# A change to a kernel

A Trainium2 kernel in raw Bass. Each change is traced through the code before it is run; then its result is given, and at the end why.

## The inputs

From the reference program:

~~~python
D_MODEL = 1024
BATCH = 1
SEQ = 256
DEPTH = 2
CTX_LEN = 256
GRID_W = 64
N_HEADS = 8
HEAD_DIM = 64
V_DIM = 2 * HEAD_DIM
QK_W = N_HEADS * 2 * HEAD_DIM
ATTN_WIDTH = N_HEADS * V_DIM
N_FGROUPS = 4
FGROUP_DIM = 128
FOURIER_WIDTH = N_FGROUPS * FGROUP_DIM
F_OFF = 2 * QK_W + ATTN_WIDTH
G_OFF = F_OFF + FOURIER_WIDTH
IN_WIDTH = G_OFF + 2 * D_MODEL
D_FF = 2816
AXIS_DIM = HEAD_DIM // 2
ROPE_BASE = 10000.0
Q_BLOCK = 128
N_MOD = 9
EPS = 1e-6
DEPTH_2 = 1
HEAD_DIM_A = 64
WIDTH_A = D_MODEL // 2
N_HEADS_A = WIDTH_A // HEAD_DIM_A
HEAD_DIM_B = 64
WIDTH_B = D_MODEL // 2
N_HEADS_B = WIDTH_B // HEAD_DIM_B
CONV_K = 5
CHUNK = 64
N_DIR = 2
N_GROUPS = 4
EXPERTS_PER_GROUP = 8
N_EXPERTS = N_GROUPS * EXPERTS_PER_GROUP
TOP_K = 2
D_EXPERT = D_MODEL // 4
N_MOD_2 = 6
NEG_INF = -1e30
SPLIT_WIDTHS = (3 * WIDTH_A, WIDTH_A, 2 * N_DIR * N_HEADS_A,
                2 * WIDTH_B, WIDTH_B, WIDTH_B, 2 * N_DIR * N_HEADS_B, 2 * D_MODEL)
D_IN = sum(SPLIT_WIDTHS)
def setup_inputs(seed=0):
    out = dict(first_inputs(seed))
    for name, value in second_inputs(seed + 1).items():
        if name != "x":
            out[name + "_2"] = value
    return out
def setup_inputs(seed=0):
    import zlib
    import numpy as np
    out = dict(_drawn_inputs(seed))
    spreads = {}
    factors = {'b_mod': 3.855,
     'b_gate': 8.0,
     'lam_params': 3.078,
     'subln_g': 2.938,
     'ada_b_2': 4.746,
     'norm_mix_g_2': 8.0,
     'norm_ffn_g_2': 8.0,
     'gdn_norm_g_2': 8.0,
     'mlstm_i_bias_2': 64.0,
     'mlstm_f_bias_2': 3.054,
     'mlstm_norm_g_2': 64.0,
     'final_norm_g_2': 8.107}
    for name, (base, spread) in spreads.items():
        noise = np.random.default_rng([zlib.crc32(name.encode()), seed]).standard_normal(out[name].shape)
        drawn = base * np.exp(spread * noise) if base else spread * noise
        out[name] = __import__('jax').numpy.asarray(drawn.astype(out[name].dtype))
    for name, factor in factors.items():
        out[name] = (out[name] * factor).astype(out[name].dtype)
    return out
~~~

## The kernel

This version passes the check below. Parts that the changes do not touch are left out, as marked.

~~~python
import itertools
import math
from contextlib import ExitStack
import numpy as np
import concourse.bass as bass
from concourse import mybir
ALU = mybir.AluOpType
ACT = mybir.ActivationFunctionType
AX = mybir.AxisListType
F32 = mybir.dt.float32
F32R = mybir.dt.float32r
D = 1024
# ... lines 13 to 43 left out
    for half, pos in ((0, t // 64), (1, t % 64)):
# ... lines 45 to 62 left out
    for dr in range(2):
# ... lines 64 to 95 left out
    def take(self, *event):
        b = self.i
        self.i = (b + 1) % len(self.tiles)
        old, self.held[b] = self.held[b], event
        self.book[(self.name,) + event] = b
        return self.tiles[b], old
    def of(self, *event):
        return self.tiles[self.known[(self.name,) + event] if self.known else 0]
# ... lines 104 to 106 left out
    def inc(self, *event, by=1):
        self.n += by
        if event:
            self.mark(*event)
        return self.sem, by
# ... lines 112 to 122 left out
    def take(self, n):
        new, self.steps = self.steps[:n], self.steps[n:]
        return new
# ... lines 126 to 131 left out
def ffn_units(l, f):
    out = []
    for half in range(2):
        c = 0
        for m in (1, 1, 2, 2, 2, 2, 1) if (l, f, half) == (0, 0, 0) else (2, 2, 2, 2, 2, 1):
            load = ("fin", l, f, half * 11 + c, m)
            for q in range(m):
                for x in range(2):
                    out.append((("in", l, f, half, c + q, x), load, (q, x), (q, x) == (0, 0), (q, x) == (m - 1, 1)))
            c += m
        for j2 in range(4):
            load = ("fout", l, f, half, j2)
            for q in range(2):
                for part in range(2):
                    out.append((("out", l, f, half, 2 * j2 + q, part), load, (q, part), (q, part) == (0, 0),
                                (q, part) == (1, 1)))
    return out
def mix_units(l, kind):
    out = []
    if kind == "in":
        loads = [("win", l, c * 512, 512) for c in (2, 3, 0, 1)] + [("winv", l, 2048 + c * 512, 512) for c in range(2)] \
            + [("win", l, 3072, 512)]
        for load in loads:
            for q in range(4):
                out.append(((kind, l, len(out)), load, q, q == 0, q == 3))
        return out
    def unit(load, q, n):
        out.append(((kind, l, len(out)), load, q, q == 0, q == n - 1))
# ... lines 160 to 191 left out
def load_order():
    out = [("wmodk", ch) for ch in FIRST_CHUNKS[0:2]]
    def feeder(units, ahead):
        units = list(units)
        def get():
            while units and get.n < get.i + ahead + 1:
                u = units.pop(0)
                get.n += 1
                if u[3]:
                    out.append(u[1])
# ... lines 202 to 204 left out
    def ffn(l, f):
# ... lines 206 to 209 left out
        for half in range(2):
            for p in range(11):
                get()
                if (l, f, half, p) == (0, 0, 0, 0):
                    out.insert(len(out) - 1, ("wmodk", FIRST_CHUNKS[2]))
                    out.append(("wmodk", FIRST_CHUNKS[3]))
# ... lines 216 to 240 left out
    out.append(("gates2",))
    out.extend(("win2", o, 512) for o in (512, 0, 1024))
    out.append(("router",))
# ... lines 244 to 251 left out
    slot, before, turn, held = {}, {}, 0, {}
# ... lines 253 to 260 left out
        before[load] = held.get(slot[load])
        held[slot[load]] = load
    return slot, before
def interleave(gens, window, apart=0):
    gens, live, turns = iter(gens), [], apart
    while True:
        turns += 1
        while len(live) < window and (turns > apart or not live):
# ... lines 269 to 272 left out
            live.append(g)
# ... lines 274 to 282 left out
def program(nc, ws, cols_d, c0_d, c1_d, c2_d, c3_d, eup_d, edn_d, out_d, known):
    with ExitStack() as ctx:
        book = {}
        def sb(name, shape):
# ... lines 287 to 292 left out
        def at(*event):
            name, value = known[event] if known else ("columns_in", 1)
            return sems[name], value
# ... lines 296 to 306 left out
        sums = tally("psum_sum_done")
# ... lines 308 to 316 left out
        X = sb("X", [128, 8, 512])
        wr = [sb(f"wr{i}", [128, SLOTW]) for i in range(SLOTS)]
        arena = (nc.sbuf_base + 31) // 32 * 32
        U = sb("U", [128, 8, 512])
        BIG = sb("BIG", [128, 24576])
        CA = sb("CA", [128, 2048])
        extra_ids = ctx.enter_context(nc.sbuf_tensor("extra_ids", [128, 48], mybir.dt.uint32))
        CC = sb("CC", [128, NC0])
        K = sb("K", [128, NCOL])
        M = sb("M", [128, 2, 2, 72])
        M2 = sb("M2", [128, 48])
        SC = sb("SC", [128, 3, 8])
        AB = sb("AB", [128, 2, 8])
        GT = sb("GT", [128, 2, 8])
        rs_at = (nc.sbuf_base + 31) // 32 * 32
        RS = sb("RS", [128, 512])
        st = sb("st", [128, 64])
        eps = sb("eps", [128, 1])
        acc_at = (nc.sbuf_base + 31) // 32 * 32
        ACC = sb("acc", [128, 1024])
        acc = [ACC[:, 0:512], ACC[:, 512:1024]]
        ROT = sb("rot", [128, 2048])
# ... lines 339 to 344 left out
        psum = Ring(ps_tiles, book, known, "psum")
# ... lines 346 to 365 left out
        FS = [(over(f"fh{i}", o, [128, 1024]), over(f"fl{i}", o + 1024, [128, 1024]))
              for i, o in enumerate((23552, 25600, 0, 2048))]
# ... lines 368 to 433 left out
        def products(e, out, pairs, first, last):
            for n, (l, r) in enumerate(pairs):
# ... lines 436 to 533 left out
        def act_begin(e):
            e.wait_ge(*at("columns"))
            for i, k in enumerate(("c", "cx", "c2")):
                e.activation(SC[:, i, :], col(k), ACT.Silu).then_inc(*act.inc())
            act.mark("silu c")
            act_log_exp(e)
# ... lines 540 to 545 left out
        def act_first_norm(e, name, segs, shift, sp):
            act_inverse_root(e, name, "load", 512)
            def norm(k):
                u = u_tiles.of("u", name, k)
                e.wait_ge(*at("scaled", name, k))
                for c, (lo, hi) in enumerate(segs):
# ... lines 552 to 558 left out
            for k in range(4):
                norm(k)
# ... lines 561 to 563 left out
            for k in range(4, 8):
                norm(k)
# ... lines 566 to 613 left out
        root, rinv = st[:, 48:52], st[:, 52:56]
# ... lines 615 to 664 left out
        def dve_gains(e, segs, gain, scale, ks=slice(0, 8)):
# ... lines 666 to 908 left out
        def dve_add_x(e, name, j, b, gate, segs):
            for c, (lo, hi) in enumerate(segs):
# ... lines 911 to 929 left out
        def pe_ffn(e, l, f, prev, segs, nb_free):
# ... lines 931 to 939 left out
            for p in range(2):
                for x in range(2):
                    first.append(sp.use() + psum.take("gated", name, 0, p, x))
# ... lines 943 to 977 left out
            for half in range(2):
# ... lines 979 to 990 left out
                for j in range(8 - len(held)):
# ... lines 992 to 994 left out
                    for part, (k0, k1) in enumerate(((0, 8), (8, 11))):
# ... lines 996 to 1022 left out
        def act_ffn(e, l, f, prev, segs, last_gain=None):
# ... lines 1024 to 1038 left out
            for half in range(2):
# ... lines 1040 to 1052 left out
                if half:
                    act_log_exp(e)
# ... lines 1055 to 1124 left out
        FL = [nc.alloc_sbuf_tensor_at(f"FL{g}", [128, 512], F32R, offset=o)
              for g, o in enumerate((acc_at, acc_at + 2048, rs_at, arena + 4 * 28672))]
# ... lines 1127 to 1146 left out
        def gate_splits(l):
            jobs = mix_jobs(l)
            last = len(jobs) - 1
            done = [max(n for n, (h, s) in enumerate(jobs) if h == head) for head in (3, 5)]
# ... lines 1151 to 1154 left out
        def pe_mixer(e, l, prev, nb_free):
# ... lines 1156 to 1235 left out
            def dft(i, part):
# ... lines 1237 to 1247 left out
                else:
                    r = rot.of("dft2", l, s, g)
                    e.wait_ge(*at("f1", l, s, g))
                    for x, (table, lo, hi) in enumerate(((cs, 0, 129), (ss, 129, 256))):
# ... lines 1252 to 1284 left out
            for j in range(8):
                gate_tile(j, 1)
                for h in HEADS_AT.get(j, ()):
                    b, old = psum.take("head root", l, h)
# ... lines 1289 to 1334 left out
        def act_mixer(e, l, prev):
# ... lines 1336 to 1346 left out
            for n, qk in enumerate((1, 0)):
# ... lines 1348 to 1369 left out
            act_log_exp(e)
# ... lines 1371 to 1396 left out
            def head_root(h):
                q = rot.of("head scaled", l, h)
                e.wait_ge(*at("head sum", l, h))
                e.activation(q[:, 0:T], psum.of("head root", l, h)[:, 0:T], ACT.Ln, scale=1.0 / 128, bias=eps[:, :]).then_inc(
                    *act.inc("head root", l, h))
# ... lines 1402 to 1448 left out
            def gate(j, x):
                g, old = rot.take("merged", l, j) if x == 0 else rot.take("side", l, j)
                if old:
                    e.wait_ge(*at(*old))
                e.wait_ge(*at(*units[(GATE_L, GATE_F)[x](j)][0], "used"))
                b = psum.of("gate", l, j, x) if (j, x) != (0, 1) else NB
                e.activation(g[:, 0:T], b[:, 0:T], ACT.Sigmoid, bias=col(f"bg{l}", 8 * x + j, 1)).then_inc(
                    *act.inc("gate", l, j, x))
            for j in range(8):
                later = HEADS_AT[j] if j in HEADS_AT and j else ()
                if later:
                    act_log_exp(e)
# ... lines 1461 to 1473 left out
            act_log_exp(e)
# ... lines 1475 to 1493 left out
        def dve_mixer(e, l, prev, add):
# ... lines 1495 to 1534 left out
            for n, (h, s) in enumerate(jobs):
# ... lines 1536 to 1596 left out
                e.tensor_tensor(ga[:, 0:T], ga[:, 0:T], SIDE[:, j, 0:T], ALU.add).then_inc(*dve.inc("both", l, j))
# ... lines 1598 to 1657 left out
        SB = BIG[:, cross_at:cross_at + 4096].rearrange("p (s x) -> p s x", s=4)
        hbT = BIG[:, inv_at + 2304:inv_at + 3328].rearrange("p (f t) -> p f t", t=256)
# ... lines 1660 to 1663 left out
        vau = vtok.rearrange("p t (h e) -> p t h e", e=128)
# ... lines 1665 to 1673 left out
        UGH, UGL = [over(n, 4096 * (u_slot - 4) + 2048 * i, [128, 8, 256]) for i, n in enumerate(("UGH", "UGL"))]
        OAH, OAL = over("OAH", 4096, [128, 4, 256]), over("OAL", 4096 + oa_at, [128, 4, 256])
        late_low = [over(f"late{i}", 4096 * (i - 4), [128, 4096]) for i in range(4)]
        late_sets = [over(f"lh{i}", 4096 + o, [128, 1024])
                     for i, o in enumerate([cross_at + 1024 * x for x in range(4)] + [uv_at + 1024, inv_at, inv_at + 1024, 1024])]
# ... lines 1679 to 1700 left out
        def act_late_high(e, n):
            u = late_units[n]
            e.wait_ge(*at("loaded", late_load(u)))
            for free in late_free(n):
                e.wait_ge(*at(*free))
            e.copy(late_parts(u)[0], late_tile(weights(late_load(u)), u)).then_inc(*hi_done.inc("high", u))
        def dve_late_low(e, n):
            u = late_units[n]
            h, l = late_parts(u)
            e.wait_ge(*at("high", u))
            e.tensor_tensor(l, late_tile(weights(late_load(u)), u), h.bitcast(F32), ALU.subtract).then_inc(*low_done.inc("low", u))
# ... lines 1712 to 1732 left out
        tail_rot = Ring(rot_tiles, book, known, "tail rot", ("intra b", 7))
# ... lines 1734 to 1829 left out
        def pe_cols(e, tag, rows, ready):
            for x in ready:
                e.wait_ge(*at(*x))
            for tt in range(2):
# ... lines 1834 to 1836 left out
                for i, r in enumerate(rows):
# ... lines 1838 to 1844 left out
        def row_all(e, out, parts, dr, h, first=False, last=True):
# ... lines 1846 to 1890 left out
        def dve_pair_masks(e):
            for par in range(2):
                e.tensor_reduce(parity[:, par:par + 1], ident[0:64, par:64:2], AX.X, ALU.add).then_inc(*dve.inc())
# ... lines 1894 to 1896 left out
        def pe_ends(e, tag):
# ... lines 1898 to 1901 left out
            for par in range(2):
                i = e.matmul(b[64 * par:64 * par + 64, 0:32], parity[:, par:par + 1].to_broadcast([64, 64]),
# ... lines 1904 to 1908 left out
        def dve_softplus(e, tag, dst, src, tmp):
            e.scalar_tensor_tensor(out=tmp, in0=src, scalar=-1.0, in1=src, op0=ALU.mult, op1=ALU.min).then_inc(
                *dve.inc("neg abs", tag))
# ... lines 1912 to 1916 left out
        def act_softplus(e, tag, tmp):
            e.wait_ge(*at("neg abs", tag))
# ... lines 1919 to 1949 left out
        def pe_gdn_rows(e):
# ... lines 1951 to 1954 left out
            for tt in range(2):
                for x, r in enumerate((BC, LK)):
# ... lines 1957 to 1997 left out
        def pe_blocks(e, h):
            f, pp = idx(h)
# ... lines 2000 to 2012 left out
            for tt in range(2):
                tk = slice(tt * 128, tt * 128 + 128)
                i = e.matmul(b[:, tk], kf[pp, f, tk], kf[pp, f, tk], start=True, stop=True, skip_group_check=True)
# ... lines 2016 to 2080 left out
        def pe_chunks(e, h):
            f, pp = idx(h)
# ... lines 2083 to 2095 left out
            for tt in range(2):
                tk = slice(tt * 128, tt * 128 + 128)
                e.matmul(b[:, tk], kf[pp, f, tk], kf[pp, f, tk], start=True, stop=True, skip_group_check=True)
                i = e.matmul(b[:, 256 + tt * 128:384 + tt * 128], kf[pp, f, tk], qf[pp, f, tk], start=True, stop=True,
# ... lines 2100 to 2104 left out
        def dve_chunks(e, h):
            b = psum.of("products", h)
            e.wait_ge(*at("products sum", h))
            for x, (tag, to) in enumerate((("cross", CROSS), ("intra", intra))):
# ... lines 2109 to 2116 left out
        def dve_rhs(e, h):
# ... lines 2118 to 2120 left out
            for x, (src, o) in enumerate(((vtok, 64), (ktok, 0))):
# ... lines 2122 to 2146 left out
        def pe_solve_last(e, f):
# ... lines 2148 to 2154 left out
            z = [halves_of(rhs_rot.of("solved", f, par)) for par in range(2)]
            for a in range(4):
                for par in range(2):
                    h = 2 * f + par
                    e.matmul(b[:, par * 256 + a * 64:par * 256 + a * 64 + 64], INV[:, 4 * h + a, :], z[par][:, a, 0, :], start=True,
                             stop=True, skip_group_check=True)
            for a in range(4):
                for par in range(2):
                    h = 2 * f + par
                    i = e.matmul(b2[64 * par:64 * par + 64, a * 128:a * 128 + 128], z[par][:, a, 1, :], INV[:, 4 * h + a, :], start=True,
# ... lines 2165 to 2239 left out
        def pe_scan_a(e):
            for s in range(4):
                if s > 0:
                    for par in range(2):
                        b, old = psum.take("v new", s, par)
# ... lines 2245 to 2249 left out
                        for dr in range(2):
                            n, tt, pb = chunk_of(s, dr)
                            pp = slice(64 * par, 64 * par + 64)
                            for f in range(4):
                                i = e.matmul(b[pb, f * 64:f * 64 + 64], wT[pp, 2 * f + dr, 64 * n:64 * n + 64],
                                             SP[pp, s, (dr * 4 + f) * 64:(dr * 4 + f) * 64 + 64], start=True, stop=True,
                                             skip_group_check=True)
                        i.then_inc(*sums.inc("ws", s, par))
                yield
                if s < 3:
                    for dr in range(2):
# ... lines 2261 to 2266 left out
                        for h in range(8):
                            f, pp = idx(h)
                            i = e.matmul(b[pp, f * 64:f * 64 + 64], KD[s % 2][pb, h * 64:h * 64 + 64],
# ... lines 2270 to 2273 left out
        def dve_scan_a(e):
            for s in range(4):
                dve_kend(e, "gdn", s, CTE[:, :, 128:192])
                if s > 0:
                    for par in range(2):
                        e.wait_ge(*at("ws", s, par))
                        for dr in range(2):
                            n, tt, pb = chunk_of(s, dr)
                            uh = uv[pb, dr, tt, :].rearrange("p (f r e) -> p f r e", r=2, e=64)[:, :, par, :]
                            e.tensor_tensor(uh, uh, psum.of("v new", s, par)[pb, 0:256].rearrange("p (f e) -> p f e", e=64),
                                            ALU.subtract).then_inc(*dve.inc())
                        dve.mark("v new", s, par)
# ... lines 2286 to 2336 left out
        def act_proj_b(e):
            for tt in range(2):
                e.wait_ge(*at("v proj b", tt))
                e.copy(vau[:, tt, :, 0:64], psum.of("v b", tt)[:, :].rearrange("p (h e) -> p h e", e=64)).then_inc(*act.inc("v b", tt))
                act_late_high(e, tt)
            for q in range(4):
                act_o_gate(e, q)
                if q % 2:
                    act_late_high(e, 2 + q // 2)
# ... lines 2346 to 2365 left out
        def pe_branch(e, j):
# ... lines 2367 to 2373 left out
            for k in range(4):
                if j == 0:
                    e.wait_ge(*at("mlstm out", k))
                i = e.matmul(b[:, 0:256], w[:, k, j * 128:j * 128 + 128], hbT[:, k, :], start=k == 0, stop=k == 3,
# ... lines 2378 to 2381 left out
        def pe_gate_a(e, j):
            pe_late_tile(e, "gate a", j)
            u = "branch pair", j // 2
            h, l = late_parts(u)
            cols = slice(128 * (j % 2), 128 * (j % 2) + 128)
            b, old = psum.take("branch", 0, j)
            if old:
                e.wait_ge(*at(*old))
            if j % 2 == 0:
                e.wait_ge(*at("low", u))
            for k in range(4):
                if j == 0:
                    e.wait_ge(*at("oa parts", k))
                i = products(e, b[:, 0:256], three(h[:, k, cols], l[:, k, cols], OAH[:, k, :], OAL[:, k, :]), k == 0, k == 3)
            i.then_inc(*sums.inc("branch proj", 0, j))
            if j % 2:
                sums.mark("branch pair", j // 2, "used")
            if j == 7:
                sums.mark("slot free", ("br2", 0))
        def act_gate_a(e, j):
            e.wait_ge(*at("gate a proj", j))
            e.activation(ym[:, j, :], psum.of("gate a", j)[:, 0:256], ACT.Sigmoid).then_inc(*act.inc("gate a", j))
        def dve_gate_a(e, j):
            e.wait_ge(*at("gate a", j))
            e.wait_ge(*at("branch proj", 0, j))
            e.tensor_tensor(ym[:, j, :], psum.of("branch", 0, j)[:, 0:256], ym[:, j, :], ALU.mult).then_inc(*dve.inc("branch", 0, j))
        def dve_proj_b(e):
            for tt in range(2):
                e.memset(vau[:, tt, :, 64:128], 1.0).then_inc(*dve.inc("v ones", tt))
                yield
            for n in range(2):
                dve_late_low(e, n)
# ... lines 2414 to 2511 left out
        def act_second(e, prev):
            act_norm_pair(e, "nmix", prev, m2[:, 0])
            act_log_exp(e)
# ... lines 2515 to 2520 left out
            for n in range(9):
# ... lines 2522 to 2528 left out
                if n == 5:
                    act_log_exp(e)
                    act_gdn_logs(e, 0)
                    act_to_tokens(e, "k a", ktok)
            act_log_exp(e)
# ... lines 2534 to 2551 left out
            for h in range(8):
# ... lines 2553 to 2558 left out
                if h == 3:
                    for n in (8, 10):
                        act_silu_square(e, n)
                    act_log_exp(e)
# ... lines 2563 to 2569 left out
            act_log_exp(e)
# ... lines 2571 to 2575 left out
            act_log_exp(e)
# ... lines 2577 to 2579 left out
        def dve_second(e, prev):
# ... lines 2581 to 2622 left out
            for n, _ in enumerate(dve_beside(e)):
# ... lines 2624 to 2648 left out
        def pe_gdn_out(e):
            pe_gate_b(e, 0)
            e.wait_ge(*at("scan a"))
            for f in range(4):
# ... lines 2653 to 2655 left out
                par_of = [(par, 2 * f + par, slice(64 * par, 64 * par + 64)) for par in range(2)]
                for tt in range(2):
                    for dr in range(2):
                        for par, h, pp in par_of:
                            e.matmul(b[pp, tt * 128:tt * 128 + 128], uv[:, dr, tt, h * 64:h * 64 + 64],
                                     intra[:, h, dr * 256 + tt * 128:dr * 256 + tt * 128 + 128], start=(tt == 0 and dr == 0),
                                     stop=False, skip_group_check=True)
                for dr in range(2):
                    for n in range(4):
# ... lines 2665 to 2668 left out
                        for par, h, pp in par_of:
                            i = e.matmul(b[pp, 64 * n:64 * n + 64], SP[pp, s, o:o + 64], qg[pp, 2 * f + dr, 64 * n:64 * n + 64],
# ... lines 2671 to 2673 left out
                b, old = psum.take("o root", f)
                if old:
                    e.wait_ge(*at(*old))
                e.wait_ge(*at("o square", f))
                e.matmul(b[:, 0:256], bones, heads_rot.of("gdn out", f)[:, 0:256], start=True, stop=True,
                         skip_group_check=True).then_inc(*sums.inc("o norm", f))
        def act_log_exp(e):
            e.preload_act_table_set("natural_log_exp_and_others")
        def act_gdn_out(e):
            act_gate_b(e, 0)
            for f in range(4):
                r, old = heads_rot.take("gdn out", f)
                if old:
                    e.wait_ge(*at(*old))
                e.wait_ge(*at("o", f))
                e.copy(oaT[:, f, :], psum.of("o square", f)[:, 0:256]).then_inc(*act.inc())
                e.wait_ge(*act.now())
                e.activation(r[:, 0:256], oaT[:, f, :], ACT.Square).then_inc(*act.inc("o square", f))
                e.wait_ge(*at("o norm", f))
                e.activation(r[:, 256:512], psum.of("o root", f)[:, 0:256], ACT.Ln, scale=1.0 / 64, bias=eps[:, :]).then_inc(*act.inc())
                e.wait_ge(*act.now())
                e.activation(r[:, 256:512], r[:, 256:512], ACT.Exp, scale=-0.5).then_inc(*act.inc("o root", f))
                act_gate_b(e, f + 1)
                act_late_high(e, 4 + f)
                if f:
                    act_oa_high(e, f - 1)
                if f == 2:
                    e.wait_ge(*at("o", 3))
                    act_pick(e, "qi", PICKB)
        def dve_gdn_out(e):
            dve_late_low(e, 2)
            for f in range(4):
                r = heads_rot.of("gdn out", f)
                e.wait_ge(*at("o root", f))
                e.scalar_tensor_tensor(out=oaT[:, f, :], in0=oaT[:, f, :], scalar=col("gdn"), in1=r[:, 256:512], op0=ALU.mult,
                                       op1=ALU.mult).then_inc(*dve.inc())
                e.wait_ge(*dve.now())
                if f == 0:
                    e.wait_ge(*at("z open"))
                e.tensor_tensor(oaT[:, f, :], oaT[:, f, :], zs[:, f, :], ALU.mult).then_inc(*dve.inc("gdn out", f))
                dve_late_low(e, 3 + f)
                if f > 1:
                    dve_oa_low(e, f - 2)
        def pe_mlstm(e):
            pe_to_tokens(e, "k b", kb, ("mlstm conv",))
            e.wait_ge(*at("end rows", "mlstm"))
            pe_cols(e, "mlstm", [RB[2], RB[6]], [("gates b",)])
            pe_pairs(e, "qi", PICKB, RH4, "b4")
            pe_ends(e, "mlstm")
            for h in range(8):
                f, pp = idx(h)
                b, old = psum.take("exp decay", "mlstm", h)
                if old:
                    e.wait_ge(*at(*old))
                if h == 0:
                    e.wait_ge(*at("row parts", "b7"))
                mask_all(e, b[:, :], NEGR, 2)
                for dr in range(2):
                    i = row_all(e, b[:, dr * 256:dr * 256 + 256], RH7, dr, h)
                i.then_inc(*sums.inc("decay", "mlstm", h))
                b, old = psum.take("intra b", h)
                if old:
                    e.wait_ge(*at(*old))
                for tt in range(2):
                    tk = slice(tt * 128, tt * 128 + 128)
                    i = e.matmul(b[:, tk], kb[pp, f, tk], qb[pp, f, tk], start=True, stop=True, skip_group_check=True)
                i.then_inc(*sums.inc("kq", "mlstm", h))
                if h in (1, 3, 5):
                    pe_gate_b(e, 5 + h // 2)
            for s in range(3):
                for dr in range(2):
                    n, tt, pb = chunk_of(s, dr)
                    b, old = psum.take("sb half", s + 1, dr)
                    if old:
                        e.wait_ge(*at(*old))
                    e.wait_ge(*at("kd", "mlstm", s))
                    for h in range(8):
                        f, pp = idx(h)
                        i = e.matmul(b[pp, f * 128:f * 128 + 128], KD[s % 2][pb, h * 64:h * 64 + 64], vau[pb, tt, h, :],
                                     start=True, stop=True, skip_group_check=True)
# ... lines 2754 to 2760 stand in the diff
                    e.wait_ge(*at(*old))
                if f == 0:
                    e.wait_ge(*at("row parts", "b5"))
# ... lines 2764 to 2792 stand in the diff
                    e.wait_ge(*at(*old))
                e.wait_ge(*at("h sum", f))
                e.matmul(b[:, 0:256], bones, hbT[:, f, :], start=True, stop=True, skip_group_check=True).then_inc(*sums.inc("mean", f))
                return b
            def variance(f, b):
                e.wait_ge(*at("b square", f))
# ... lines 2799 to 2807 stand in the diff
        def act_mlstm(e):
            act_to_tokens(e, "k b", ktok)
            act_oa_high(e, 3)
            act_cols(e, "mlstm", 2)
            e.wait_ge(*at("cols", "mlstm", 1))
            for h in range(8):
                r, old = decay_rot.take("intra b", h)
                if old:
                    e.wait_ge(*at(*old))
                e.wait_ge(*at("decay", "mlstm", h))
                b = psum.of("exp decay", "mlstm", h)
                for dr in range(2):
                    for tt in range(2):
                        o = dr * 256 + tt * 128
                        e.activation(r[:, o:o + 128], b[:, o:o + 128], ACT.Exp,
                                     bias=CTB[:, tt, 0, 32 * dr + h:32 * dr + h + 1]).then_inc(*act.inc())
                act.mark("exp decay", "mlstm", h)
                if h in (1, 3, 5):
                    act_gate_b(e, 5 + h // 2)
                if h % 2:
                    act_late_high(e, 8 + h // 2)
# ... lines 2829 to 2865 stand in the diff
            dve_oa_low(e, 3)
            dve_end_blocks(e, "mlstm", MP[:, 20:24])
            e.wait_ge(*at("cols", "mlstm", 1))
            for _ in dve_pairs(e, "qi", qg, qb):
                pass
            dve_ends(e, "mlstm")
            for s in range(2):
                dve_kend(e, "mlstm", s, CTB[:, :, 1, :])
            for h in range(8):
                r = decay_rot.of("intra b", h)
                e.wait_ge(*at("kq", "mlstm", h))
                e.wait_ge(*at("exp decay", "mlstm", h))
                e.tensor_tensor(intra[:, h, :].rearrange("p (d i) -> p d i", d=2),
                                psum.of("intra b", h)[:, 0:256].unsqueeze(1).to_broadcast([128, 2, 256]),
                                r[:, :].rearrange("p (d i) -> p d i", d=2), ALU.mult).then_inc(*dve.inc("intra b", h))
                if h in (2, 4, 6, 7):
                    dve_late_low(e, {2: 8, 4: 9, 6: 10, 7: 11}[h])
            e.memset(SB[:, 0, :], 0.0).then_inc(*dve.inc())
            e.wait_ge(*dve.now())
            for s in range(3):
                for dr in range(2):
                    n, tt, pb = chunk_of(s, dr)
                    e.tensor_tensor(SB[:, s + 1, dr * 512:dr * 512 + 512].rearrange("p (f e) -> p f e", e=128),
                                    SB[:, s, dr * 512:dr * 512 + 512].rearrange("p (f e) -> p f e", e=128),
                                    EX[:, dr * 4:dr * 4 + 4, n:n + 1].to_broadcast([128, 4, 128]), ALU.mult).then_inc(*dve.inc())
                    e.wait_ge(*dve.now())
                    e.wait_ge(*at("kv b", s, dr))
                    e.tensor_tensor(SB[:, s + 1, dr * 512:dr * 512 + 512], SB[:, s + 1, dr * 512:dr * 512 + 512],
                                    psum.of("sb half", s + 1, dr)[:, :], ALU.add).then_inc(*dve.inc("sb half", s + 1, dr))
                    e.wait_ge(*dve.now())
                if s == 0:
                    dve_kend(e, "mlstm", 2, CTB[:, :, 1, :])
                if s < 2:
                    dve_gate_a(e, s)
                for n in ((12,), (13, 14), (15,))[s]:
                    dve_late_low(e, n)
# ... lines 2902 to 2914 stand in the diff
                e.wait_ge(*at("mean", f))
                e.scalar_tensor_tensor(out=hbT[:, f, :], in0=psum.of("b root", f)[:, 0:256], scalar=-1.0 / 64, in1=hbT[:, f, :],
                                       op0=ALU.mult, op1=ALU.add).then_inc(*dve.inc("centred", f))
            def scale(f):
                r = tail_rot.of("b norm", f)
                e.wait_ge(*at("b root", f))
                e.scalar_tensor_tensor(out=hbT[:, f, :], in0=hbT[:, f, :], scalar=col("mln", f, 1), in1=r[:, 256:512],
# ... lines 2922 to 2940 stand in the diff
        router_w = weights(("router",)).rearrange("p (k n) -> p k n", k=8)
        router_terms = ACC[:, 600:888].rearrange("p (k n) -> p k n", k=8)
        router_shift, router_sum = ACC[:, 960:996], ACC[:, 888:924]
        row_logits = RS[0:36, 256:512]
        token_root = st[:, 60:62]
        ffn_shift = m2[:, 3]
        YH, YL = over("YH", 4096 + 12288, [128, 8, 256]), over("YL", 4096 + 14336, [128, 8, 256])
        out_sets = [tuple(over(f"{name}{i}", 4096 + o + 1024 * x, [128, 8, 128]) for x, name in enumerate(("oh", "ol")))
                    for i, o in enumerate((8192, 18432))]
        def out_weights(j):
            w = weights(("wout2", j // 4)).rearrange("p (x k n) -> p x k n", x=2, k=8)
            return w[:, j % 4 // 2, :, j % 2 * 128:j % 2 * 128 + 128]
        def act_out_high(e, j):
            if j % 4 == 0:
                e.wait_ge(*at("loaded", ("wout2", j // 4)))
            e.wait_ge(*(at("out 2", j - 2) if j >= 2 else at("mlstm out", 3)))
            e.copy(out_sets[j % 2][0][:, :, :], out_weights(j)).then_inc(*hi_done.inc("high", ("out 2", j)))
        def dve_out_low(e, j):
            h, l = out_sets[j % 2]
            e.wait_ge(*at("high", ("out 2", j)))
            e.tensor_tensor(l[:, :, :], out_weights(j), h[:, :, :].bitcast(F32), ALU.subtract).then_inc(
                *low_done.inc("low", ("out 2", j)))
            if j % 4 == 3:
                low_done.mark("slot free", ("wout2", j // 4))
        def pe_merge(e):
            for j in range(8):
                pe_branch(e, j)
            tail_psum.held[:] = psum.held[4:7]
            def out(j, ks):
                h, l = out_sets[j % 2]
                if ks[0] == 0:
                    b, old = tail_psum.take("x", "mix2", j)
                    if old:
                        e.wait_ge(*at(*old))
                    e.wait_ge(*at("low", ("out 2", j)))
                    out.bank = b
                for k in ks:
                    if j == 0:
                        e.wait_ge(*at("ym low", k))
                    i = products(e, out.bank[:, 0:256], three(h[:, k, :], l[:, k, :], YH[:, k, :], YL[:, k, :]), k == 0, k == 7)
                if ks[-1] == 7:
                    i.then_inc(*sums.inc("out 2", j))
            def turn(j):
                e.wait_ge(*at("x", "mix2", j))
                for tt in range(2):
                    x = 2 * tt + j // 4
                    if j % 4 == 0 and psum.held[x]:
                        e.wait_ge(*at(*psum.held[x]))
                    i = transp(e, xt_bank[x][:, j % 4 * 128:j % 4 * 128 + 128], XN[:, j, tt * 128:tt * 128 + 128])
                    if j % 4 == 3:
                        i.then_inc(*moved.inc("x turned", x))
            def rows(j):
                if j == 0:
                    e.wait_ge(*at("router gains"))
                    e.wait_ge(*at("first block out"))
                i = e.matmul(NB[0:36, 0:256], router_w[:, j, :], XN[:, j, :], start=j == 0, stop=j == 5, skip_group_check=True)
                if j == 5:
                    i.then_inc(*sums.inc("router rows"))
            def logits(j, tt, b):
                return e.matmul(b[:, 64 * tt:64 * tt + 36], XN[:, j, tt * 128:tt * 128 + 128], router_w[:, j, :], start=False,
                                stop=j == 7, skip_group_check=True)
            def token_sums(q, b, first):
                for t in range(2):
                    i = e.matmul(b[:, t:t + 1], q[:, t * 128:t * 128 + 128], ones[:, 0:1], start=first and t == 0, stop=not first,
                                 skip_group_check=True)
                return i
            for j in range(7):
                out(j, range(8))
                if j == 1:
                    b, old = tail_psum.take("router shift")
                    if old:
                        e.wait_ge(*at(*old))
                    e.wait_ge(*at("router terms"))
                    e.matmul(b[:, 0:36], ones, router_sum, start=True, stop=True, skip_group_check=True).then_inc(
                        *sums.inc("router shift sums"))
                if j:
                    turn(j - 1)
                    rows(j - 1)
            out(7, range(6))
            lg, old = tail_psum.take("logits")
# ... lines 3021 to 3039 left out
        def act_merge(e):
            act_log_exp(e)
# ... lines 3042 to 3116 left out
        count, extra, upto, before = (small(32) for _ in range(4))
# ... lines 3118 to 3137 left out
        places.append((U[:, 4:8, :].rearrange("p a b -> p (a b)"), ("mlstm out", 3)))
        places += wr_half[0:2]
        places.append((BIG[:, 16384:16384 + UNIT], ("branch proj", 1, 7)))
        places.append((X[:, 0:4, :].rearrange("p a b -> p (a b)"), ("x", "mix2", 3)))
        places.append((ROT[:, :], ("stats", "mix2")))
        places += wr_half[2:5]
        places.append((BIG[:, 21504:21504 + UNIT], ("ym low", 7)))
        places += wr_half[5:6] + u_half[1:2]
        places.append((X[:, 4:8, :].rearrange("p a b -> p (a b)"), ("x", "mix2", 7)))
        places.append((BIG[:, 18432:18432 + UNIT], ("out 2", 7)))
# ... lines 3148 to 3151 left out
        free = [(m, place[1]) for m, place in enumerate(places)]
        for load in eloads:
            place_of[load], free_with[load] = free.pop(0)
            if place_of[load] not in once:
                free.append((place_of[load], ("slot free", load)))
# ... lines 3157 to 3397 left out
        def pe_up(e, p, h):
# ... lines 3399 to 3405 left out
            for k in range(4 * h, 4 * h + 4):
                if p % 2 == 0 and k % 2 == 0:
                    e.wait_ge(*at("collected", p // 2, k // 2))
                for x, n in enumerate(slots_of(p)):
# ... lines 3410 to 3415 left out
        def pe_turn(e, p):
# ... lines 3417 to 3420 left out
            for tt, r in enumerate(slot_rows(p)):
                i = transp(e, b[:, 256 + 128 * tt:384 + 128 * tt], r)
            i.then_inc(*moved.inc("act turned", p))
        def pe_down(e, p, hs=(0, 1)):
# ... lines 3425 to 3427 left out
            for h in hs:
# ... lines 3429 to 3431 left out
                for q in range(2):
                    for x, n in enumerate(slots_of(p)):
# ... lines 3434 to 3513 left out
        def act_experts(e):
# ... lines 3515 to 3530 left out
            act_log_exp(e)
# ... lines 3532 to 3582 left out
        def _(e):
# ... lines 3584 to 3586 left out
            for n, load in enumerate(loads):
# ... lines 3588 to 3744 left out
def kernel(**inputs):
    import concourse.bacc as _bacc
    from concourse.bass_utils import run_bass_kernel_spmd as _run
    I = {k: np.asarray(v) for k, v in inputs.items()}
# ... lines 3749 to 3763 left out
    for key in [("x",)] + loads:
        a = pack(key, I)
        w[n:n + a.size] = a.reshape(-1)
        n += a.size
# ... lines 3768 to 3771 left out
~~~

## The check

Each version is built for the chip and then run in the instruction-level simulator with its race detector on. The run must end, and the outputs must be finite and agree with the reference within bounds. A version can fail by a data race, a semaphore race, a deadlock, NaN or inf, wrong values, a read of memory that it has not written, or a refusal by the build. The simulator fills memory that was never written with NaN and refuses most reads of bytes that still belong to an earlier tile.

## Change 1, to the kernel above

~~~diff
--- before.py
+++ after.py
@@ -2754,7 +2754,6 @@
                     i.then_inc(*sums.inc("kv b", s, dr))
                 sums.mark("state", "mlstm", s)
                 pe_gate_a(e, s)
-            pe_gate_a(e, 3)
             def numbers(f):
                 b, old = psum.take("floor", f)
                 if old:
@@ -2764,29 +2763,29 @@
                 for dr in range(2):
                     i = row_both(e, b[:, dr * 256:dr * 256 + 256], PICKB, RH5, dr, f)
                 i.then_inc(*sums.inc("floor rows", f))
-                for dr in range(2):
-                    b, old = psum.take("h b", f, dr)
+                for x, tag in ((1, "sizes"), (0, "h b")):
+                    b, old = psum.take(tag, f)
                     if old:
                         e.wait_ge(*at(*old))
-                    if f == 0 and dr == 0:
+                    if f == 0 and x:
                         e.wait_ge(*at("sb half", 3, 1))
                     par_of = [(par, 2 * f + par, slice(64 * par, 64 * par + 64)) for par in range(2)]
-                    for x in range(2):
-                        vs = slice(64 * x, 64 * x + 64)
+                    vs = slice(64 * x, 64 * x + 64)
+                    for dr in range(2):
                         for tt in range(2):
                             for par, h, pp in par_of:
-                                e.matmul(b[pp, x * 256 + tt * 128:x * 256 + tt * 128 + 128], vau[:, tt, h, vs],
+                                e.matmul(b[pp, dr * 256 + tt * 128:dr * 256 + tt * 128 + 128], vau[:, tt, h, vs],
                                          intra[:, h, dr * 256 + tt * 128:dr * 256 + tt * 128 + 128],
-                                         start=(x == 0 and tt == 0), stop=False, skip_group_check=True)
+                                         start=(dr == 0 and tt == 0), stop=False, skip_group_check=True)
                         for n in range(4):
                             s = n if dr == 0 else 3 - n
                             if s == 0:
                                 continue
                             o = dr * 512 + f * 128 + 64 * x
                             for par, h, pp in par_of:
-                                i = e.matmul(b[pp, x * 256 + 64 * n:x * 256 + 64 * n + 64], SB[pp, s, o:o + 64],
+                                i = e.matmul(b[pp, dr * 256 + 64 * n:dr * 256 + 64 * n + 64], SB[pp, s, o:o + 64],
                                              qg[pp, 2 * f + dr, 64 * n:64 * n + 64], start=False, stop=True, skip_group_check=True)
-                    i.then_inc(*sums.inc("num", f, dr))
+                    i.then_inc(*sums.inc("size" if x else "num", f))
             def mean(f):
                 b, old = psum.take("b root", f)
                 if old:
@@ -2799,9 +2798,17 @@
                 e.matmul(b[:, 256:512], bones, tail_rot.of("b norm", f)[:, 0:256], start=True, stop=True,
                          skip_group_check=True).then_inc(*sums.inc("var", f))
             numbers(0)
-            for f in range(4):
-                if f < 3:
-                    numbers(f + 1)
+            pe_gate_a(e, 3)
+            numbers(1)
+            b = mean(0)
+            pe_gate_a(e, 4)
+            variance(0, b)
+            numbers(2)
+            b = mean(1)
+            numbers(3)
+            variance(1, b)
+            pe_gate_a(e, 5)
+            for f in (2, 3):
                 b = mean(f)
                 pe_gate_a(e, 4 + f)
                 variance(f, b)
@@ -2829,37 +2836,50 @@
             e.wait_ge(*act.now())
             e.activation(gb, gb, ACT.Sigmoid).then_inc(*act.inc("gates b open"))
             e.activation(og, og, ACT.Sigmoid).then_inc(*act.inc("o gates open"))
-            for j in range(4):
+            def gate(j):
                 act_gate_a(e, j)
-                for n in ((12,), (13, 14), (15,), (16, 17))[j]:
+                for n in ((12,), (13, 14), (15,), (16, 17), (18,), (19,), (), ())[j]:
                     act_late_high(e, n)
+            for j in range(3):
+                gate(j)
             def sizes(f):
                 r, old = tail_rot.take("h sum", f)
                 if old:
                     e.wait_ge(*at(*old))
-                for dr in range(2):
-                    e.wait_ge(*at("num", f, dr))
-                    e.activation(r[:, 256 * dr:256 * dr + 256], psum.of("h b", f, dr)[:, 256:512], ACT.Abs).then_inc(
-                        *act.inc("abs", f, dr))
-            act_log_exp(e)
-            sizes(0)
-            for f in range(4):
-                if f < 3:
-                    sizes(f + 1)
+                e.wait_ge(*at("size", f))
+                e.activation(r[:, :], psum.of("sizes", f)[:, :], ACT.Abs).then_inc(*act.inc("sizes", f))
+            def square(f):
                 r, old = tail_rot.take("b norm", f)
                 if old:
                     e.wait_ge(*at(*old))
                 e.wait_ge(*at("centred", f))
                 e.activation(r[:, 0:256], hbT[:, f, :], ACT.Square).then_inc(*act.inc("b square", f))
-                act_gate_a(e, 4 + f)
-                if f < 2:
-                    act_late_high(e, 18 + f)
-                act_log_exp(e)
+            def root(f):
+                r = tail_rot.of("b norm", f)
                 e.wait_ge(*at("var", f))
                 e.activation(r[:, 256:512], psum.of("b root", f)[:, 256:512], ACT.Ln, scale=1.0 / 64, bias=eps[:, :]).then_inc(
                     *act.inc())
                 e.wait_ge(*act.now())
                 e.activation(r[:, 256:512], r[:, 256:512], ACT.Exp, scale=-0.5).then_inc(*act.inc("b root", f))
+            sizes(0)
+            gate(3)
+            sizes(1)
+            square(0)
+            gate(4)
+            act_log_exp(e)
+            root(0)
+            sizes(2)
+            square(1)
+            sizes(3)
+            root(1)
+            gate(5)
+            square(2)
+            gate(6)
+            act_log_exp(e)
+            root(2)
+            square(3)
+            root(3)
+            gate(7)
         def dve_mlstm(e):
             dve_late_low(e, 7)
             dve_oa_low(e, 2)
@@ -2902,13 +2922,14 @@
             def ratios(f):
                 bg, r = psum.of("floor", f), tail_rot.of("h sum", f)
                 e.wait_ge(*at("floor rows", f))
-                e.wait_ge(*at("abs", f, 1))
+                e.wait_ge(*at("sizes", f))
                 e.tensor_tensor(r[:, :], bg[:, :], r[:, :], ALU.max).then_inc(*dve.inc("floor", f))
                 e.wait_ge(*dve.now())
                 e.reciprocal(r[:, :], r[:, :]).then_inc(*dve.inc())
                 e.wait_ge(*dve.now())
-                e.tensor_tensor(hbT[:, f, :], psum.of("h b", f, 0)[:, 0:256], r[:, 0:256], ALU.mult).then_inc(*dve.inc("h b", f, 0))
-                e.tensor_tensor(r[:, 256:512], psum.of("h b", f, 1)[:, 0:256], r[:, 256:512], ALU.mult).then_inc(*dve.inc("h b", f, 1))
+                e.wait_ge(*at("num", f))
+                e.tensor_tensor(hbT[:, f, :], psum.of("h b", f)[:, 0:256], r[:, 0:256], ALU.mult).then_inc(*dve.inc())
+                e.tensor_tensor(r[:, 256:512], psum.of("h b", f)[:, 256:512], r[:, 256:512], ALU.mult).then_inc(*dve.inc("h b", f))
                 e.wait_ge(*dve.now())
                 e.tensor_tensor(hbT[:, f, :], hbT[:, f, :], r[:, 256:512], ALU.add).then_inc(*dve.inc("h sum", f))
             def centre(f):
@@ -2922,19 +2943,28 @@
                                        op0=ALU.mult, op1=ALU.mult).then_inc(*dve.inc("b norm", f))
                 e.wait_ge(*dve.now())
                 e.tensor_tensor(hbT[:, f, :], hbT[:, f, :], og[:, f, :], ALU.mult).then_inc(*dve.inc("mlstm out", f))
-            for j in (2, 3):
-                dve_gate_a(e, j)
+            dve_gate_a(e, 2)
+            ratios(0)
+            dve_gate_a(e, 3)
             dve_late_low(e, 16)
             dve_late_low(e, 17)
-            ratios(0)
-            for f in range(4):
-                centre(f)
-                if f < 3:
-                    ratios(f + 1)
-                dve_gate_a(e, 4 + f)
-                if f < 2:
-                    dve_late_low(e, 18 + f)
-                scale(f)
+            ratios(1)
+            centre(0)
+            dve_gate_a(e, 4)
+            dve_late_low(e, 18)
+            scale(0)
+            centre(1)
+            ratios(2)
+            ratios(3)
+            scale(1)
+            dve_gate_a(e, 5)
+            dve_late_low(e, 19)
+            centre(2)
+            dve_gate_a(e, 6)
+            scale(2)
+            centre(3)
+            scale(3)
+            dve_gate_a(e, 7)
         XN = U[:, 0:4, :].rearrange("p a (b t) -> p (a b) t", b=2)
         xt_bank = ps_tiles[0:4]
         tail_psum = Ring(ps_tiles[4:7], book, known, "tail psum")
~~~

### Trace

1. The diff, hunk by hunk.
 - PE `mlstm`: `pe_gate_a(e, 3)` leaves its place before `numbers`.
 - PE `numbers`: psum tags `("h b", f, dr)` become `("sizes", f)` (x=1) and `("h b", f)` (x=0). Columns are now indexed by `dr`; the events become `size` and `num`.
 - PE tail: explicit order of numbers, mean, variance and gate 3..7.
 - ACT: `gate`, `sizes`, `square` and `root` are split out and reordered. One Abs covers 512 columns, and there are fewer `act_log_exp` calls.
 - DVE `ratios`: waits on `sizes` and `num`, reads one `h b` bank, releases it once.
 - DVE tail: reordered, with `dve_gate_a(e, 7)` now after `scale(3)`.

2. Accumulation in the new banks. For x=1, `start=(dr == 0 and tt == 0)` is issued once per `par`, on partitions 0:64 and 64:128, so in different quadrants. The Trainium skill's PSUM page says `first_mm` clears the bits of the bank in the written quadrants only. Does dr=1 then add to stale data? Columns 256:512 had their bits cleared by the dr=0 start and are first written at dr=1, so that write overwrites. The SB products then add: dr=0 uses n=1,2,3, and dr=1 uses n=0,1,2 (n=3 gives s=0). The last `i` is dr=1, n=2, par=1, which is the last matmul of the bank, so `size`/`num` rises after all of it. The sums are whole.

3. Layout at the readers. The floor bank holds dr at `dr * 256`. `sizes` puts Abs of columns 0:512 into `r`, dr at the same places. `ratios` takes the max and reciprocal, then multiplies `h b` columns 0:256 by `r[:, 0:256]` and 256:512 by the other half. The values match the old arrangement. The release `dve.inc("h b", f)` sits on the second multiply, after both reads, and `dve.now()` covers the first before the add. Each VectorE instruction has one PSUM input.

4. Is every name produced? `("sizes", f)` comes from ACT, `("size", f)` and `("num", f)` from PE, `("h b", f)` from DVE. The ring's `old` tuple uses the take tag, and each tag has an event of that name: floor, sizes, h b, b root, gate a, branch. No printed line keeps a reference to `abs` or to a three-part `num`/`h b`.

5. PSUM ring. `ps_tiles[0:4]`, `ps_tiles[4:7]` and `psum.held[4:7]` give 7 banks. Takes, with the tile freed in brackets: floor0 (sb 2,1), sizes0 (ga1), hb0 (br1), ga3 (sb 3,0), br3 (sb 3,1), floor1 (ga2), sizes1 (br2), hb1 (floor0), root0 (sizes0), ga4 (hb0), br4 (ga3), floor2 (br3), sizes2 (floor1), hb2 (sizes1), root1 (hb1), floor3 (root0), sizes3 (ga4), hb3 (br4), ga5 (floor2), br5 (sizes2), root2 (hb2), ga6 (root1), br6 (floor3), root3 (sizes3), ga7 (hb3), br7 (ga5). The total is the same as before, so the merge starts on the same bank.

6. Can the first trip lock? DVE does gate 2, then `ratios(0)`, which needs ACT `sizes(0)` (after gate 2 and high 15) and PE `num` 0. If high 15 waits for a use in PE gate 3, that gate needs only sb 3,0, sb 3,1, numbers(0) and low 13, all before DVE's low 15. PE then runs gate 3 and numbers(1); hb1 needs floor0 from `ratios(0)`. DVE gate 3 needs ACT gate 3, which follows `sizes(0)`. It closes.

7. Middle trip. DVE `ratios(1)`, then `centre(0)`: needs PE mean 0, issued after numbers(1), with `h sum` 0 done. ACT `square(0)` follows `centre(0)`; gate 4 needs PE gate 4, which precedes `variance(0)`. ACT root(0) then lets floor3 be taken. numbers(2) needs br3, floor1, sizes1, all earlier. mean 1 needs hb1. ACT `square(1)` needs `centre(1)`, which DVE places before `ratios(2)`. numbers(3) needs root0, ga4, br4, all done. ACT `sizes(3)` precedes root(1), and PE numbers(3) precedes variance(1), so the orders agree.

8. Does high 18, now as before ahead of root(0), wait for PE gate 5? `late_free` is left out. In the passing order the ring gave gate 5 the bank of root0, so high 18 cannot have depended on gate 5 there. High 16 and 17 came before `sizes(0)`, so they depend on gate 3 at most, and PE gate 3 comes before anything needing ACT gate 3. High 19 follows ACT gate 5 as before.

9. Last trip. gate 5 needs floor2 and sizes2; mean 2 needs hb2; gate 6 needs root1 and floor3; ACT square(2), gate 6, root(2) match PE gate 6 then variance(2). mean 3, gate 7, variance(3) need sizes3, hb3, ga5. DVE `centre(3)` precedes ACT square(3); root(3) precedes `scale(3)`. No cycle.

10. tail_rot. The take order remains h sum 0, h sum 1, b norm 0, h sum 2, b norm 1, h sum 3, b norm 2, b norm 3. Each old event (`intra b` 7, `h sum` or `b norm`) follows the last reader. `root` uses `of` on the tile its own `square` took earlier.

11. What does gate 7 after `scale(3)` lose? Waiters on `("mlstm out", 3)` formerly inherited gate 7. PE's reads of gate 7 are still covered: `mlstm out` 3 needs root 3, hence `var` 3, issued after gate 7, and matmuls complete in order. `ym[:, 7]` is not covered by it. A later DVE use of `ym[:, 7]` needs `branch proj` 1,7; the ring makes PE take the bank of br7 for branch (1, 6) after waiting on `("branch", 0, 7)`, so that projection comes after the DVE write. The merge's own DVE lines are left out.

12. `act_log_exp`: gate 4 is followed by it before root(0); sizes and square sit between root(0) and root(1). The skill's ScalarE page says Abs is in every set, and that a compiler pass puts a load before each activation that needs one. Gates 5..7 return to Sigmoid, with `act_log_exp` before root(2) and at the head of `act_merge`.

13. hbT, from `inv_at + 2304` to `inv_at + 3328`, lies past the late sets that end at `inv_at + 2048` and short of the one at `uv_at + 1024`, so the earlier `ratios(0)` does not touch units 16 and 17.

14. Weighing: no fault was found. The riskiest access is the later use of `ym[:, 7]`, closed by `psum.take` returning `("branch", 0, 7)` to PE before branch (1, 6). Unprinted `late_free` and merge lines leave some doubt. The forecast is a pass.

Verdict before the run: it passes the check (chance of passing: 83 in 100).

### Result

The version passed the check. It also gave the right result on a Trainium2 chip.

## Why change 1 passed

A near version failed with a data race:

~~~text
PsumBankConflict: PSUM bank conflict (core 0): PE WRITE(ps5) and the earlier Activation READ(ps5) both use PSUM bank 5, partitions 0-31, and nothing orders them: the earlier instruction is Activation instruction #1490 and engine PE is only synchronized with Activation instructions through #1487.
Prior Instruction I-19576 : ACT Activation wait:S[psum_sum_done]>=809 out=[dt.float32@rot_set:[[2048, 128], [1, 256]]] in=[dt.float32@ps5_set+256:[[512, 128], [1, 256]], 0, 1, 0] func=ActivationFunctionType.Abs  update:S[act_results]++1
[cut]
~~~

From that version to this one (the hunks that bear on the fault; one other is left out):

~~~diff
--- before.py
+++ after.py
@@ -2764,21 +2764,18 @@
                     i = row_both(e, b[:, dr * 256:dr * 256 + 256], PICKB, RH5, dr, f)
                 i.then_inc(*sums.inc("floor rows", f))
-                banks = []
-                for dr in range(2):
-                    b, old = psum.take("h b", f, dr)
+                for x, tag in ((1, "sizes"), (0, "h b")):
+                    b, old = psum.take(tag, f)
                     if old:
                         e.wait_ge(*at(*old))
-                    banks.append(b)
-                if f == 0:
-                    e.wait_ge(*at("sb half", 3, 1))
-                par_of = [(par, 2 * f + par, slice(64 * par, 64 * par + 64)) for par in range(2)]
-                for x in (1, 0):
+                    if f == 0 and x:
+                        e.wait_ge(*at("sb half", 3, 1))
+                    par_of = [(par, 2 * f + par, slice(64 * par, 64 * par + 64)) for par in range(2)]
                     vs = slice(64 * x, 64 * x + 64)
-                    for dr, b in enumerate(banks):
+                    for dr in range(2):
                         for tt in range(2):
                             for par, h, pp in par_of:
-                                e.matmul(b[pp, x * 256 + tt * 128:x * 256 + tt * 128 + 128], vau[:, tt, h, vs],
+                                e.matmul(b[pp, dr * 256 + tt * 128:dr * 256 + tt * 128 + 128], vau[:, tt, h, vs],
                                          intra[:, h, dr * 256 + tt * 128:dr * 256 + tt * 128 + 128],
-                                         start=(x == 1 and tt == 0), stop=False, skip_group_check=True)
+                                         start=(dr == 0 and tt == 0), stop=False, skip_group_check=True)
                         for n in range(4):
                             s = n if dr == 0 else 3 - n
@@ -2787,7 +2784,7 @@
                             o = dr * 512 + f * 128 + 64 * x
                             for par, h, pp in par_of:
-                                i = e.matmul(b[pp, x * 256 + 64 * n:x * 256 + 64 * n + 64], SB[pp, s, o:o + 64],
+                                i = e.matmul(b[pp, dr * 256 + 64 * n:dr * 256 + 64 * n + 64], SB[pp, s, o:o + 64],
                                              qg[pp, 2 * f + dr, 64 * n:64 * n + 64], start=False, stop=True, skip_group_check=True)
-                        i.then_inc(*sums.inc("size" if x else "num", f, dr))
+                    i.then_inc(*sums.inc("size" if x else "num", f))
             def mean(f):
                 b, old = psum.take("b root", f)
@@ -2850,8 +2847,6 @@
                 if old:
                     e.wait_ge(*at(*old))
-                for dr in range(2):
-                    e.wait_ge(*at("size", f, dr))
-                    e.activation(r[:, 256 * dr:256 * dr + 256], psum.of("h b", f, dr)[:, 256:512], ACT.Abs).then_inc(
-                        *act.inc("abs", f, dr))
+                e.wait_ge(*at("size", f))
+                e.activation(r[:, :], psum.of("sizes", f)[:, :], ACT.Abs).then_inc(*act.inc("sizes", f))
             def square(f):
                 r, old = tail_rot.take("b norm", f)
~~~

The place most easily broken is ACT's Abs beside PE's numerators. The rule, from the Trainium skill's PSUM page, is that two engines may not access one bank and 32-partition quadrant at once, even in disjoint columns. The message enforces the same unit.

In the near version both halves shared a bank. The x=1 matmuls filled columns 256:512 and raised `size`; ACT then ran `psum.of("h b", f, dr)[:, 256:512]` through Abs, while PE went on to the x=0 matmuls in columns 0:256 of the same bank. No wait separates them. The message shows that reader: Abs on `ps5_set+256`, 256 columns, against a PE write to bank 5. The writer is not named; likely an x=0 matmul, because the next taker of the bank waits on `("h b", f, dr)`, which DVE, in the kernel before change 1, raises after waiting for `abs` (the near version's own DVE lines are not printed).

Here `for x, tag in ((1, "sizes"), (0, "h b")):` with `psum.take(tag, f)` gives each half its own bank. `i.then_inc(*sums.inc("size" if x else "num", f))` rises after the bank's last matmul, so PE has finished there before Abs starts. The next taker waits on `("sizes", f)`, which the Abs raises; `("h b", f)` is raised by the second DVE multiply.

The trace in hindsight. The forecast was right. Steps 2 and 5 decided it: `size` follows the bank's last matmul, and the next takers of the four sizes banks wait on the Abs (root0 on sizes0, hb2 on sizes1, br5 on sizes2, root3 on sizes3). 

The trace never asked whether Abs meets a PE write in the same bank; step 14 named `ym[:, 7]` as the riskiest access instead. Left-out lines carry step 5 (that `pe_late_tile` takes a psum bank), step 6 (low 13), step 8 (`late_free`), step 11 (`pe_branch` and the merge on DVE) and step 13 (`late_parts` and the values of `inv_at` and `uv_at`). The pass settles those doubts for the simulator, and the chip gave the right result.

To carry over. When a change signals one half of a PSUM bank early so that another engine can read it, check whether PE still writes the other half: the conflict goes by bank and quadrant, so unless PE waits for the reader before it writes the other half, the signal must follow the bank's last matmul or the halves need separate banks or quadrants.
